# A change to a kernel

A Trainium2 kernel in Tile. Each change is traced through the code before it is run; then its result is given, and at the end why.

## The inputs

From the reference program:

~~~python
D_MODEL = 4096
BATCH = 1
SEQ = 256
DEPTH = 1
MIX_WIDTH = D_MODEL
ML_HEADS = 8
ML_DV = MIX_WIDTH // 2 // ML_HEADS
ML_DQK = ML_DV // 2
ML_WIDTH = ML_HEADS * ML_DV
ML_QK_WIDTH = ML_HEADS * ML_DQK
ML_CHUNK = 64
ML_CONV = 4
NSA_HEADS = 16
NSA_HD = (MIX_WIDTH - ML_WIDTH) // NSA_HEADS
NSA_GROUPS = 4
NSA_HPG = NSA_HEADS // NSA_GROUPS
NSA_WIDTH = NSA_HEADS * NSA_HD
NSA_KV_WIDTH = NSA_GROUPS * NSA_HD
CMP_STRIDE = 16
CMP_LEN = 2 * CMP_STRIDE
CMP_HIDDEN = 2 * NSA_HD
SEL_LEN = 64
SEL_TOPK = 16
SEL_QBLOCK = 64
WIN = 512
WIN_QBLOCK = 128
N_BRANCH = 3
REL_BUCKETS = 32
REL_MAX_DIST = 128
PLE_DIM = 256
EPS = 1e-6
NEG_INF = -1e30
FORCE_SCORE = 1e4
IN_SPLITS = (ML_QK_WIDTH, ML_QK_WIDTH, ML_WIDTH, ML_WIDTH, ML_WIDTH, ML_HEADS, ML_HEADS,
             NSA_WIDTH, NSA_KV_WIDTH, NSA_KV_WIDTH, NSA_KV_WIDTH, NSA_KV_WIDTH,
             NSA_KV_WIDTH, NSA_KV_WIDTH, NSA_HEADS * N_BRANCH, NSA_WIDTH)
IN_WIDTH = sum(IN_SPLITS)
_drawn_inputs = setup_inputs
def setup_inputs(seed: int = 0) -> dict:
    key = jax.random.key(seed)
    ks = jax.random.split(key, 20)
    L = DEPTH
    def nrm(k, shape, s):
        return s * jax.random.normal(k, shape, jnp.float32)
    return {
        'x': nrm(ks[0], (BATCH, SEQ, D_MODEL), 1.0),
        'p': nrm(ks[1], (DEPTH, BATCH, SEQ, PLE_DIM), 1.0),
        'norm_w': 1.0 + nrm(ks[2], (L, D_MODEL), 0.05),
        'w_in': nrm(ks[3], (L, D_MODEL, IN_WIDTH), D_MODEL ** -0.5),
        'ml_conv_w': nrm(ks[4], (L, ML_CONV, 2 * ML_QK_WIDTH), ML_CONV ** -0.5),
        'ml_i_bias': nrm(ks[5], (L, ML_HEADS), 0.1),
        'ml_f_bias': 3.0 + nrm(ks[6], (L, ML_HEADS), 0.5),
        'ml_head_norm_w': 1.0 + nrm(ks[7], (L, ML_HEADS, ML_DV), 0.05),
        'nsa_q_norm_w': 1.0 + nrm(ks[8], (L, NSA_HD), 0.05),
        'nsa_k_norm_w': 1.0 + nrm(ks[9], (L, N_BRANCH, NSA_HD), 0.05),
        'cmp_pe_k': nrm(ks[10], (L, CMP_LEN, NSA_HD), 0.1),
        'cmp_pe_v': nrm(ks[11], (L, CMP_LEN, NSA_HD), 0.1),
        'cmp_k_w1': nrm(ks[12], (L, CMP_LEN * NSA_HD, CMP_HIDDEN), (CMP_LEN * NSA_HD) ** -0.5),
        'cmp_k_w2': nrm(ks[13], (L, CMP_HIDDEN, NSA_HD), CMP_HIDDEN ** -0.5),
        'cmp_v_w1': nrm(ks[14], (L, CMP_LEN * NSA_HD, CMP_HIDDEN), (CMP_LEN * NSA_HD) ** -0.5),
        'cmp_v_w2': nrm(ks[15], (L, CMP_HIDDEN, NSA_HD), CMP_HIDDEN ** -0.5),
        'rel_bias': nrm(ks[16], (REL_BUCKETS, NSA_HEADS), 0.5),
        'w_out': nrm(ks[17], (L, MIX_WIDTH, D_MODEL), MIX_WIDTH ** -0.5),
        'ple_proj': nrm(ks[18], (L, PLE_DIM, D_MODEL), PLE_DIM ** -0.5),
        'ple_gate': nrm(ks[19], (L, D_MODEL, D_MODEL), D_MODEL ** -0.5),
    }
def setup_inputs(seed=0):
    import zlib
    import numpy as np
    out = dict(_drawn_inputs(seed))
    spreads = {}
    factors = {'ml_i_bias': 64.0,
     'ml_head_norm_w': 5.669,
     'nsa_q_norm_w': 8.0,
     'nsa_k_norm_w': 8.0,
     'cmp_pe_k': 8.0,
     'cmp_pe_v': 5.381,
     'rel_bias': 6.063}
    for name, (base, spread) in spreads.items():
        noise = np.random.default_rng([zlib.crc32(name.encode()), seed]).standard_normal(out[name].shape)
        drawn = base * np.exp(spread * noise) if base else spread * noise
        out[name] = __import__('jax').numpy.asarray(drawn.astype(out[name].dtype))
    for name, factor in factors.items():
        out[name] = (out[name] * factor).astype(out[name].dtype)
    return out
~~~

## The kernel

This version passes the check below. Parts that the changes do not touch are left out, as marked.

~~~python
from collections import deque
from contextlib import ExitStack
import numpy as np
import concourse.bass as bass
import concourse.tile as tile
from concourse import mybir
from concourse._compat import with_exitstack
from concourse.masks import make_identity
F32 = mybir.dt.float32
F32R = mybir.dt.float32r
AF = mybir.ActivationFunctionType
OP = mybir.AluOpType
AX = mybir.AxisListType
S = 256
D = 4096
EPS = 1e-6
NEG = -1e30
NCMP = 15
HD = 128
COLS = {"kc": 10256, "vc": 10768, "ks": 11280, "vs": 11792, "kw": 12304, "vw": 12816}
COLS.update({f"nq{i}": 8208 + 512 * i for i in range(4)})
COLS.update({f"mq{i}": 512 * i for i in range(2)})
COLS.update({f"mk{i}": 1024 + 512 * i for i in range(2)})
COLS.update({f"mv{i}": 2048 + 512 * i for i in range(4)})
GATES = [("nz", 0), ("nz", 1), ("mz", 0), ("mo", 0), ("mz", 1), ("mo", 1)]
GATE0 = {"nz": 13376, "mz": 6144, "mo": 4096}
PAIRS = [("kc", "vc"), ("ks", "kw"), ("vs", "vw"), ("mv0", "mv1"), ("mv2", "mv3")]
# ... lines 28 to 35 stand in the diff
    p = [("C", k) for k in head]
    for m, k in zip(mixed, between):
        ms = m if isinstance(m, tuple) else (m,)
        p += [("a", x) for x in ms] + [("C", k)] + [("c", x) for x in ms]
    return p + [("C", k) for k in tail]
def _seq(*items):
    p = []
    for x in items:
        if "/" in x:
            x, *q = x.split("~")
            m, k = x.split("/")
            p += [("qa", int(i)) for i in q]
            p += _plan((), (int(m),), (int(k),), ())
            p += [("qc", int(i)) for i in q]
        else:
            p.append(("C", int(x)))
    return p
PROJ = [("p", 0), ("p", 1)]
FULL = _plan((0,), (3, 5, 7, 9, 11, 13, 1), (2, 4, 6, 8, 10, 12, 14), (15,))
SHIFT = _plan((0,), MIXED, (1, 2, 4, 6, 8, 10), (12, 14, 15))
PLANS = {g: FULL for g in (-5, -4, -3, -2, 1, 2)}
PLANS[P1] = _plan(range(9), (9, 11, 13), (10, 12, 14), (15,))
PLANS[P2] = _plan((0, 1, 2, 4), (9, 11, 13, 3, 5), (6, 7, 8, 10, 12), (14, 15))
PLANS[P3] = _plan((0, 1, 2, 4, 6), (9, 11, 5, 13, 3), (7, 8, 10, 12, 14), (15,))
PLANS[P4] = _plan((0,), (9, 11, 13, 3, 5, 7, 1), (2, 4, 6, 8, 10, 12, 14), (15,))
PLANS[P5] = _plan((0, 1, 2, 4), (3, 9, 5, 11, 7), (6, 8, 10, 12, 13), (14, 15))
PLANS[-6] = _plan((0, 1, 2, 3, 4, 5, 6, 8), (7, 9, 13), (10, 11, 12), (14, 15))
PLANS[-5] = _plan((0,), (7, 9, 13, 11, 3, 5, 1), (2, 4, 6, 8, 10, 12, 14), (15,))
PLANS[1] = _plan((0,), (9, 11, 13, 3, 5, 7, 1), (2, 4, 6, 8, 10, 12, 14), (15,))
HOMES = {
    "u": {9: ("nat2", 0), 11: ("nat2", 1), 13: ("nat3", 0), 7: ("nat3", 1), 3: ("a", 0), 5: ("a", 1), 1: ("qt", None)},
    "w": {9: ("nat1", 0), 11: ("nat1", 1), 3: ("b", 0), 5: ("b", 1), 13: ("a", 0), 7: ("a", 1)},
    "x": {9: ("sq", None), 11: ("pt", None), 3: ("qt", None), 5: ("qt", None), 1: ("b", 0), 15: ("b", 1)},
    "y": {3: ("qt", None), 5: ("qt", None), 7: ("sq", None), 13: ("pt", None), 9: ("b", 0), 11: ("b", 1), 1: ("a", 0),
          15: ("a", 1)},
}
HOMES["r"] = HOMES["y"]
# ... lines 73 to 79 stand in the diff
PLANS[7] = _plan((0,), (), (), ()) + PROJ + _plan((), MIXED, (1, 2, 4, 6, 8, 10), (12, 14, 15))
class Acc:
    def __init__(self, n):
        self.n, self.i, self.t = n, 0, None
@with_exitstack
def hymba_block(ctx: ExitStack, tc: tile.TileContext, a, out: bass.AP):
    nc = tc.nc
    MM = nc.tensor.matmul
    cp = ctx.enter_context(tc.tile_pool(name="consts", bufs=1))
    sm_ = ctx.enter_context(tc.tile_pool(name="smalls", bufs=1))
    wk = ctx.enter_context(tc.tile_pool(name="work", bufs=1))
    psp = ctx.enter_context(tc.tile_pool(name="psum", bufs=1, space=bass.MemoryType.PSUM))
    drp = ctx.enter_context(tc.tile_pool(name="dram", bufs=1, space=bass.MemoryType.DRAM))
    ctx.enter_context(tc.manual_schedule())
    def bank(bset, i, shape):
        if bset:
            return side(i, shape)
        return psp.tile(shape, F32, tag=f"mm{i // 2}", name=f"mm{i // 2}", bufs=2)
    def side(i, shape):
        return psp.tile(shape, F32, tag=f"sd{i}", name=f"sd{i}")
    def utile(shape):
        return wk.tile(shape, F32, tag="u", name="u", bufs=3)
    def sqtile(shape):
        return wk.tile(shape, F32, tag="sq", name="sq")
    def stile(shape):
        return wk.tile(shape, F32, tag="s", name="s", bufs=3)
    def pttile(shape):
        return wk.tile(shape, F32, tag="pt", name="pt", bufs=2)
    def small(shape, tag, bufs=2):
        return sm_.tile(shape, F32, tag=tag, name=tag, bufs=bufs)
    later = deque()
    def const(name, shape):
        t = cp.tile(shape, F32, name=name + "_c")
        later.append(lambda: nc.sync.dma_start(t, a[name]))
        return t
    sm_.tile([128, 16], F32, name="pad")
    nw = cp.tile([128, 32], F32, name="nw")
    nc.scalar.dma_start(nw, a["nw"])
    warm = utile([128, 512])
    nc.vector.memset(warm, 0.0)
    nc.scalar.activation(warm[:, 0:1], warm[:, 1:2], AF.Copy)
    wps = side(3, [128, 512])
    for _ in range(2):
        MM(wps, warm[:, 128:256], warm, start=True, stop=True)
    idn = cp.tile([128, 128], F32, name="idn")
    make_identity(nc, idn)
    epst = cp.tile([128, 1], F32, name="epst")
    nc.gpsimd.memset(epst, EPS)
    ones = cp.tile([8, 128], F32, name="ones")
    nc.gpsimd.memset(ones, 1.0)
    rel33 = cp.tile([33, 16], F32, name="rel33")
    nc.gpsimd.memset(rel33, NEG)
    qnw = const("qnw", [128, 1])
    knw = const("knw", [128, 3])
    later.append(lambda: nc.sync.dma_start(rel33[0:32, :], a["rel"]))
    pe = const("pe", [128, 2, 32])
    gb = const("gbias", [8, 2])
    mask01 = const("mask01", [128, 2, NCMP])
    future = const("future", [128, 128])
    fold = const("fold", [128, 64])
    cwt = const("convw", [128, 16, 4])
    hnw = const("hnw", [128, 16])
    w2 = wk.tile([128, 4, 128], F32, tag="w2", name="w2")
    later.append(lambda: nc.sync.dma_start(w2, a["w2"]))
    rt = cp.tile([128, 2], F32, name="rt")
    cw = cp.tile([128, 3], F32, name="cw")
    biasc = cp.tile([128, 23, 16], F32, name="biasc")
    nc.gpsimd.memset(biasc[:, 0:8], NEG)
    gi = cp.tile([128, 2, 64], F32, name="gi")
    sg = cp.tile([128, 2, 48], F32, name="sg")
    kct = cp.tile([128, 4, NCMP], F32, name="kct")
    vcmp = []
    mrow = cp.tile([8, 256], F32, name="mrow")
    gt = cp.tile([128, 3, 8], F32, name="gt")
    em = cp.tile([128, 2, 8], F32, name="em")
    hss = cp.tile([128, 2, 8], F32, name="hss")
    rr = cp.tile([128, 2, 8], F32, name="rr")
    mrow_d = drp.tile([8, 256], F32, name="mrow_d")
    rext_d = drp.tile([16, 384], F32, name="rext_d")
    rc_d = drp.tile([384, 16], F32, name="rc_d")
    cb_d = {kp: drp.tile([128, 2, 4, 128], F32R, name=f"cb_d{kp}") for kp in HOMES["u"]}
# ... lines 161 to 167 stand in the diff
        for queue in queues or (urgent, fifo):
            while queue:
                try:
                    next(queue[0])
                    return True
                except StopIteration:
                    queue.popleft()
        return False
    def step_dry(gens=dry):
        for g in list(gens):
            got = next(g, g)
            if got is g:
                gens.remove(g)
            elif got == "wait":
                continue
            return True
        return False
    def require(flag):
        n = 0
        while flag not in done:
            n += 1
            assert (step() or step_dry() or step_dry(sums_of_c)) and n < 10000, flag
    def rsqrt(dst, src, n):
        nc.scalar.activation(dst, src, AF.Sqrt, scale=1.0 / n, bias=epst[0:dst.shape[0]])
        nc.vector.reciprocal(dst, dst)
    def scaled(dst, ps, t, eng):
        if eng:
            nc.scalar.activation(dst, ps, AF.Copy, scale=rt[:, t:t + 1])
        else:
            nc.vector.tensor_scalar(dst, ps, rt[:, t:t + 1], None, op0=OP.mult)
    nat = [None] * 4
    def t_rms():
        ssq = small([128, 2, 4], "ssq")
        def load(j):
            nat[j] = wk.tile([128, 2, 1024], F32, tag=f"nat{j % 2}", name=f"xn{j}")
            nc.sync.dma_start(nat[j], a["x"][:, j * 1024:(j + 1) * 1024].rearrange("(t p) c -> p t c", p=128))
        while "x15" not in done:
            yield "wait"
        load(0)
        yield "wait"
        load(1)
        for j in range(4):
            for _ in range(2):
                yield "wait"
            for t in range(2):
                nc.scalar.activation(nat[j][:, t], nat[j][:, t], AF.Square, accum_out=ssq[:, t, j:j + 1])
                yield
            if j < 2:
                load(j + 2)
        ss = small([128, 2], "ss")
        nc.vector.tensor_reduce(ss, ssq, axis=AX.X, op=OP.add)
        yield
        rsqrt(rt, ss, D)
# ... lines 221 to 223 left out
    def t_onehot():
        held["oh"] = wk.tile([33, 864], F32, tag="sq", name="oh")
        nc.gpsimd.dma_start(held["oh"], a["onehot"])
        yield
    def t_tables():
        oh = held.pop("oh")
# ... lines 230 to 256 left out
    def t_c2(us):
        for kv in range(2):
            u = us[1 - kv]
            ct = wk.tile([128, 4, 256], F32, tag="qt", name="ct", bufs=2)
# ... lines 261 to 268 left out
    def t_xp():
        while "ct" not in done:
            yield "wait"
        for q in range(4):
            if q % 2 == 0:
                both_q = wk.tile([128, 2, 8, 120], F32, tag=f"nat{q // 2}", name="xq")
# ... lines 275 to 290 left out
    def t_small_a():
        st = held.pop("st")
# ... lines 293 to 300 left out
        dry.append(t_onehot())
# ... lines 302 to 354 left out
    def t_kk(us):
# ... lines 356 to 392 left out
        while "cmp" not in done:
            yield
        for i, n in enumerate(("kh", "kl")):
            held[n] = wk.tile([128, 4, 2, 256], F32R, tag=f"nat{i}", name=n)
# ... lines 397 to 410 left out
    def t_cmp_b():
        hs = held.pop("hs")
# ... lines 413 to 440 left out
        for i, tag in enumerate(("vcmp", "w2")):
            vcmp.append(wk.tile([128, 4, 128], F32R, tag=tag, name="vcmp"))
# ... lines 443 to 454 left out
    unread = deque()
    def t_evac(ps, flag):
        held[flag] = evac_u(ps, flag)
        unread.append(flag)
        yield
    def t_nq(flag, g):
        u = held.pop(flag)
        yield from normed(u)
        pp = [transposed(u, 0), transposed(u, 1)]
        unread.remove(flag)
        yield
        qh, ql = (wk.tile([128, 4, 256], F32R, tag="qt", name=n, bufs=2) for n in ("qh", "ql"))
# ... lines 467 to 471 left out
        units = [(h, t) for h in range(4) for t in range(2)]
        tb = {}
        def load_tb(h):
            tb[h] = wk.tile([128, 256], F32, tag="tb", name="tb", bufs=3)
# ... lines 476 to 489 left out
        def compressed():
# ... lines 491 to 494 left out
            bd = cm["bd"] = wk.tile([128, 2, 4, 128], F32R, tag="sq", name="bd")
# ... lines 496 to 531 left out
        def scores(i):
            h, t = units[i]
# ... lines 534 to 543 left out
        def bias_max(i):
            h, t = units[i]
# ... lines 546 to 556 left out
        def coef(i):
            h, t = units[i]
# ... lines 559 to 563 left out
        def trans(i):
            h, t = units[i]
# ... lines 566 to 569 left out
        def copy_pt(i):
            h, t = units[i]
            ptb[i] = pttile([128, 2, t + 1, 128])
            nc.vector.tensor_copy(ptb[i].rearrange("p b s k -> p (b s) k"), psd[i][:, 0:2 * t + 2])
        def pv(i):
            h, t = units[i]
# ... lines 576 to 591 left out
        for i in range(11):
# ... lines 593 to 596 left out
            split_hi(now[0] + 1 + LOOK)
# ... lines 598 to 600 left out
            if i < 8:
                behind.append(lambda i=i: (coef(i), scale(i)))
            if i == 9:
                if g % 2 == 0:
                    nat[2 + g // 2] = wk.tile([128, 2, 1024], F32, tag=f"nat{2 + g // 2}", name=f"y{2 + g // 2}")
# ... lines 606 to 611 left out
    def t_mqk(flag, k, j):
        yield
        u = held.pop(flag)
        pp = [transposed(u, 0), transposed(u, 1)]
        unread.remove(flag)
# ... lines 617 to 630 left out
        r = wk.tile([128, 4, 256], F32, tag="qt", name="mqk", bufs=2)
# ... lines 632 to 634 left out
    def t_mlstm(j):
        q, k, v = held["m0"], held["m1"], held[f"mv{j}"]
        mbs = {}
        def load_m(hl):
            mbs[hl] = wk.tile([128, 2, 128], F32, tag="tb", name="mb", bufs=3)
# ... lines 640 to 643 left out
        y = nat[j] = wk.tile([128, 2, 1024], F32, tag=f"nat{j}", name=f"y{j}")
        yield
        st = [{} for _ in range(4)]
# ... lines 647 to 650 left out
        def decay(hl):
            h, mb = 4 * j + hl, mbs.pop(hl)
# ... lines 653 to 696 left out
    def new_stat(c):
        sh[c] = wk.tile([128, 4, 256], F32R, tag=f"sh{c}", name=f"sh{c}")
        sl[c] = wk.tile([128, 4, 256], F32R, tag=f"sl{c}", name=f"sl{c}")
    cb = {}
    def mixed_tiles(kp, which):
        tag, i = HOMES[which][kp]
        if tag == "pt":
            return [wk.tile([128, 4, 128], F32R, tag="pt", name="cb", bufs=2) for _ in range(2)]
        if i is None:
            t = wk.tile([128, 2, 4, 128], F32R, tag=tag, name="cb", **({"bufs": 2} if tag == "qt" else {}))
        else:
            if (which, tag) not in held:
                held[which, tag] = wk.tile([128, 2, 2, 4, 128], F32R, tag=tag, name="cb")
            t = held[which, tag][:, i]
        return t[:, 0], t[:, 1]
    def t_fetch(kps, flag, after=None):
        while after and after not in done:
            yield "wait"
        for kp in kps:
# ... lines 716 to 720 left out
    def t_mix(kps, flag, after=None, gap=0):
        f = {}
        while after and after not in done:
            yield "wait"
        for i in range(len(kps) + 1):
# ... lines 726 to 737 left out
            for _ in range(1 + gap):
# ... lines 739 to 742 left out
            for _ in range(1 + gap):
# ... lines 744 to 747 left out
    def t_stat(chunks, weighted, bset=1, pace=2, pause=0):
# ... lines 749 to 806 left out
        under_way, waiting = deque(), deque(chunks)
        while under_way or waiting:
            for _ in range(len(under_way)):
                g = under_way.popleft()
                if next(g, g) is not g:
                    under_way.append(g)
            if waiting and pause <= 0 and waiting[0][2] in done:
                g = chunk(*waiting.popleft())
                next(g)
                under_way.append(g)
# ... lines 817 to 819 left out
    units = []
    def gemm_unit(src, mm, pre=None, post=None, kind="wide"):
        units.append(dict(src=src, mm=mm, pre=pre, post=post, kind=kind))
    ngroup = [0]
    evq = []
    def wide_group(name, w, stat_flag, post, marks=None, after=None):
# ... lines 826 to 828 left out
        evq.append(flag)
        def start():
            if prev:
                require(prev)
            box["ps"] = [bank(0, 2 - 2 * (SINGLES.index(name) % 2), [128, 512]) for _ in range(2)]
# ... lines 834 to 856 left out
    def add(*gens):
        fifo.extend(gens)
# ... lines 859 to 861 left out
        if kk == 0:
            new_stat(c)
        x = xraw[c][:, kk]
        nc.scalar.activation(sh[c][:, kk], x, AF.Copy, scale=nw[:, k:k + 1])
        nc.vector.scalar_tensor_tensor(sl[c][:, kk], x, nw[:, k:k + 1], sh[c][:, kk],
                                       op0=OP.mult, op1=OP.subtract)
    def evac(ps, flag):
        while len(unread) > 1:
            assert step()
        urgent.append(t_evac(ps, flag))
    def p1_post(name):
        kind, i = name[:2], int(name[2:])
        def post(ps, flag):
            evac(ps, flag)
            if kind == "nq":
                add(t_nq(flag, i))
            else:
                add(t_mqk(flag, int(kind == "mk"), i))
            if name == "nq3":
                dry.append(t_fetch((9, 11), "w", "nq3"))
                dry.append(t_fetch((3, 5), "w", "nq3"))
            if name == "mk0":
                add(t_mlstm(0))
                dry.append(t_fetch((13, 7), "w", "ml0"))
        return post
    def small_group():
        flag = "ev_small"
        box = {}
        evq.append(flag)
        def pre():
            require(f"oth{P1}")
            box["ps"] = side(3, [128, 512])
        for u in range(4):
            def mm(hi, lo, u=u):
                for j in range(8):
                    c, k = divmod(8 * u + j, 4)
                    MM(box["ps"][:, 0:256], hi[:, j], sh[c][:, k], start=(u == 0 and j == 0), stop=False)
                    MM(box["ps"][:, 0:256], hi[:, j], sl[c][:, k], start=False, stop=(u == 3 and j == 7))
            gemm_unit(a["w_small"][u], mm, pre if u == 0 else None,
                      (lambda: urgent.append(t_fold(box["ps"], flag))) if u == 3 else None, kind="narrow")
    cbox = {}
    def cmp_unit(u):
        def pre():
            if u == 0:
                cbox["ps"] = side(3, [128, 256])
            if u % 4 == 0:
                require(f"xq{u // 4}")
        def mm(raw, _):
            o = cbox["ps"]
            for j in range(2):
                l = 2 * u + j
                for kv in range(2):
                    MM(o[64 * kv:64 * kv + 60], xq[l // 8][:, l % 8, 60 * kv:60 * kv + 60],
# ... lines 915 to 941 stand in the diff
        yield
        ph, pl = (wk.tile([128, 2, 256], F32R, tag=tag, name=n) for n, tag in (("ph", "w2"), ("pl", "vcmp")))
        nc.scalar.activation(ph, pr, AF.Copy)
        nc.vector.tensor_sub(pl, pr, ph)
        held["ph"], held["pl"] = ph, pl
        done.add("p")
        yield
    def load_x(g):
        nat[g] = wk.tile([128, 2, 1024], F32, tag=f"nat{g}", name=f"x1_{g}")
        nc.gpsimd.dma_start(nat[g], a["x"][:, g * 1024:(g + 1) * 1024].rearrange("(t p) c -> p t c", p=128))
    def t_x1_oth(g, oth):
        p1, q5, q6, p7 = (o.t for o in oth)
        nd = nat[g]
        x, v = stile([128, 512]), stile([128, 512])
        nc.scalar.activation(x, q6, AF.Copy)
        nc.vector.tensor_sub(v, p1, x)
        nc.vector.tensor_sub(x, q5, v)
        nc.vector.tensor_add(nd[:, 0, 0:512], p1, nd[:, 0, 0:512])
        yield
        nc.vector.tensor_add(nd[:, 1, 0:512], p7, nd[:, 1, 0:512])
        nc.vector.scalar_tensor_tensor(nd[:, 1, 512:1024], p7, -1.0, nd[:, 1, 512:1024], op0=OP.mult, op1=OP.add)
        done.add(f"oth{g}")
        yield
        nc.vector.tensor_add(nd[:, 1, 0:512], nd[:, 1, 0:512], v)
        nc.vector.tensor_add(nd[:, :, 512:1024], nd[:, :, 512:1024], x[:, None, :].to_broadcast([128, 2, 512]))
        done.add(f"mix{g}")
        yield
    def t_x1_own(g, own):
        while f"mix{g}" not in done:
            yield
        for j in range(2):
            for t in range(2):
                c = nat[g][:, t, 512 - 512 * j:1024 - 512 * j]
                nc.vector.tensor_add(c, own[t][j].t, c)
        done.add(f"own{g}")
        yield
    dst, same = {}, {}
    def t_in_oth(g, oth):
        p1, q5, q6, p7 = (o.t for o in oth)
        same[g] = (lambda x: x.rearrange("p (h d) -> p h d", d=256)) if g in (P4, P5) else (lambda x: x)
        f = same[g]
        if g in (P1, P2):
            us = held[f"u{g}"] = [utile([128, 2, 512]), utile([128, 2, 512])]
            d = dst[g] = lambda j, t: us[j][:, t]
        elif g == P3:
            kept = held["v"] = wk.tile([128, 2, 2, 512], F32, tag="b", name="vsw")
            d = dst[g] = lambda j, t: kept[:, t, 1 - j]
        else:
            n = g - P4
            mv = wk.tile([128, 2176 if n == 0 else 2080], F32, tag="ab"[n], name="mv")
            kept = held[f"mv{n}"] = mv[:, 0:2056].rearrange("p (t h d) -> p t h d", t=2, h=4)
            nc.gpsimd.memset(kept[:, :, :, 256:257], 1.0)
# ... lines 994 to 1005 left out
    def t_in_own(g, own):
        while f"mix{g}" not in done:
# ... lines 1008 to 1010 left out
        if g >= P3:
            tmp = [utile([128, 2, 512]), utile([128, 2, 512])]
            for j in range(2):
                for t in range(2):
                    nc.scalar.activation(tmp[j][:, t], own[t][j].t, AF.Copy, scale=rt[:, t:t + 1])
            done.add(f"own{g}")
# ... lines 1017 to 1022 left out
        else:
            for j in range(2):
                for t in range(2):
                    nc.vector.tensor_add(d(j, t), f(own[t][j].t), d(j, t))
            done.add(f"own{g}")
# ... lines 1028 to 1032 left out
        if g == P1:
            add(t_c2(held.pop(f"u{g}")), t_small_a())
            sums_of_c.append(t_xp())
            dry.append(t_mix((1,), "u", "xq3"))
        elif g == P2:
            add(t_tables(), t_kk(held.pop(f"u{g}")))
        elif g == P4:
            add(t_cmp_b(), t_small_b())
        elif g == P5:
            add(t_mlstm(1))
            dry.extend([t_fetch((9,), "x"), t_fetch((11, 3, 5, 1), "x", "ml1"), t_mix((15,), "x", "x0m")])
# ... lines 1044 to 1058 left out
    def t_out_own(g, own, us, pj, more):
        while f"mix{g}" not in done:
            yield
        x1 = nat[g - 4]
        if g == 7:
# ... lines 1064 to 1068 left out
            def gate(i):
                j, t, c = parts[i]
                w = view(i)[0]
                if i < 3:
                    nc.vector.tensor_add(w, own[t][j].t, w)
                elif i == 3:
                    nc.vector.tensor_add(us[1][:, 1], own[1][1].t, us[1][:, 1])
                else:
                    nc.vector.tensor_add(w, more.t[:, c], w)
                nc.scalar.activation(w, w, AF.Sigmoid)
            def times(i):
                j, t, c = parts[i]
                w = view(i)[0]
                nc.vector.tensor_tensor(w, w, pj[:, j, t, c], op=OP.mult)
            def plus(i):
                w, t, c0, c = view(i)
                n = c.stop - c.start
                nc.vector.tensor_add(w, w, x1[:, t, c0:c0 + n])
                nc.sync.dma_start(out[t * 128:(t + 1) * 128, 3072 + c0:3072 + c0 + n], w)
            for f, i in ((gate, 0), (times, 0), (plus, 0), (gate, 1), (times, 1), (gate, 2), (plus, 1), (times, 2), (gate, 3),
                         (plus, 2), (times, 3), (gate, 4), (plus, 3), (times, 4), (plus, 4)):
                f(i)
            done.add("own7")
            return
        for j in range(2):
            for t in range(2):
                nc.vector.tensor_add(us[j][:, t], own[t][j].t, us[j][:, t])
        done.add(f"own{g}")
        yield
        for j in range(2):
            u = us[j]
            nc.scalar.activation(u, u, AF.Sigmoid)
            nc.vector.tensor_tensor(u, u, pj[:, j], op=OP.mult)
            yield
            c0 = 512 - 512 * j
            nc.vector.tensor_add(u, u, x1[:, :, c0:c0 + 512])
            nc.gpsimd.dma_start(out[:, (g - 4) * 1024 + c0:(g - 4) * 1024 + c0 + 512].rearrange("(t p) c -> p t c", p=128), u)
            yield
    def t_gate_own(g, own, us):
        while f"mix{g}" not in done:
            yield
        for j in range(2):
            for t in range(2):
                nc.vector.tensor_add(us[j][:, t], own[t][j].t, us[j][:, t])
        done.add(f"own{g}")
        yield
        kind, i = GATES[g + 6]
        y = nat[2 + i] if kind == "nz" else nat[i]
        for j in range(2):
            u, c0 = us[j], 512 - 512 * j
            for t in range(2):
                nc.scalar.activation(u[:, t], u[:, t], AF.Sigmoid if kind == "mo" else AF.Silu, scale=rt[:, t:t + 1])
            yield
            if kind == "mo":
                for t in range(2):
                    for h in range(2):
# ... lines 1125 to 1130 stand in the diff
    def paired(x):
        return x.rearrange("p (b a) -> p a b", a=256)
    def emit(seq, half=None):
        for acc, s, m in seq:
            o = acc.t
            if half is not None:
                o, m = o[:, 256 * half:256 * half + 256], m[:, 128 * half:128 * half + 128]
            MM(o, s, m, start=acc.i == 0, stop=acc.i == acc.n - 1)
            acc.i += 1
    def pair_group(g, w, stat):
        plan = PLANS[g]
        bset = g % 2 if g >= -6 else 0
        mixset = "u" if g < P5 else "w" if g == P5 else stat
        before = evq[-2:]
        evq.extend([f"own{g}"] * 2)
        nC, nM = (sum(1 for kind, _ in plan if kind in x) for x in (("C",), ("a", "qa")))
        own = [[Acc(6 * nC + (0 if (t, j) == (1, 0) else 3 * nM)) for j in range(2)] for t in range(2)]
        more = [Acc(12)]
        oth = [Acc(3 * nM) for _ in range(4)]
        us, pj, raw, left, tail = [], {}, {}, {c: 2 for c in range(8)}, []
        def start():
            if g <= -6:
                for flag in before:
                    require(flag)
            else:
                require(f"oth{g - 1}")
            if g in (0, 4):
                require(f"{stat}1")
            for i, (t, j) in enumerate(((0, 0), (1, 0), (0, 1), (1, 1))):
                own[t][j].t = bank(bset, (i + 2 * (P1 < g <= -6)) % 4, [128, 512])
        def start_oth():
            if g < -6:
                while fifo:
                    step([fifo])
                shut[0] = f"oth{g}"
            else:
                require(f"own{g - 1}" if g > -6 else "ml1")
            require(f"{stat}7")
            if g >= 4:
                require(f"pj{g}")
            for i in range(4):
                oth[i].t = bank(1 - bset, i, [128, 512])
        def blocks(kp):
            c, b = kp // 2, 2 * (kp % 2)
            return lambda k, t: (sh[c][:, b + k, t * 128:(t + 1) * 128], sl[c][:, b + k, t * 128:(t + 1) * 128])
        def product(acc, st, hi, lo):
            hi, lo = paired(hi), paired(lo)
            return [(acc, st[0], hi), (acc, st[1], hi), (acc, st[0], lo)]
        def both(*products):
            emit([p for ps in zip(*products) for p in ps])
        def mixed(kp, i):
            s = mixset if (mixset, kp) in cb else "w"
            return cb[s, kp][0][:, i], cb[s, kp][1][:, i]
# ... lines 1184 to 1190 left out
        def finish(kp):
            if g in (-1, 3):
                left[kp // 2] -= 1
                if not left[kp // 2]:
                    done.add(f"p{1 + (g == 3)}_{kp // 2}")
        first, first_a = [True], [True]
        def unit(src, split, mm, kp=None, opens=False, post=None):
# ... lines 1198 to 1206 left out
            units.append(dict(src=src, mm=mm, pre=pre, post=post, kind="pair", split=split))
        def sums(kp, k):
            r0, r = raw[kp]
            if k == 0:
                nc.vector.tensor_add(r0[:, 1], r0[:, 1], r0[:, 0])
                nc.vector.tensor_add(r0[:, 0], r0[:, 0], r[:, 0])
            else:
                nc.vector.tensor_add(r[:, 0], r[:, 0], r0[:, 1])
                nc.vector.tensor_add(r[:, 1], r[:, 1], r[:, 0])
        opened = deque()
        def split_and_sum(r, kp=None):
# ... lines 1218 to 1221 left out
        def c_unit(kp, k, last):
            split = split_and_sum
            def mm(hi, lo):
                bl = blocks(kp)
                if last:
                    tail.append((bl, k, hi, lo))
                    if len(tail) < (4 if g == 7 else 2):
                        return
                    if g < -6:
                        for j in range(2):
                            for bl, k_, hi, lo in tail:
                                both(*(product(own[t][j], bl(k_, t), hi[:, j], lo[:, j]) for t in range(2)))
                        return
                    more[0].t = bank(1 - bset, 0, [128, 512])
                    for acc, t, j, h in ((own[0][0], 0, 0, None), (own[1][0], 1, 0, None), (own[0][1], 0, 1, None),
                                         (own[1][1], 1, 1, 0), (more[0], 1, 1, 1)):
# ... lines 1238 to 1240 left out
                for j in range(2):
                    both(*(product(own[t][j], bl(k, t), hi[:, j], lo[:, j]) for t in range(2)))
# ... lines 1243 to 1246 left out
        def a_units(kp, summed=False):
            def split1(r):
                raw[kp] = [r]
# ... lines 1250 to 1252 left out
            def split2(r):
                if summed:
                    return split_all(r)
                raw[kp].append(r)
                opened.extend(((kp, 0), (kp, 1)))
# ... lines 1258 to 1260 left out
            def mm2(hi, lo):
                both(product(own[0][0], mixed(kp, 2), hi[:, 0], lo[:, 0]),
                     product(own[0][1], blocks(kp)(1, 0), hi[:, 1], lo[:, 1]))
            unit(w[kp, 0][:, 1:2] if summed else w[kp, 0], split1, mm1, kp, True)
            unit(w[kp, 1], split2, mm2, kp, True)
        def c_units(kp, last, summed=False):
# ... lines 1267 to 1269 left out
            def mm2(hi, lo):
                both(product(oth[2], mixed(kp, 0), hi[:, 0], lo[:, 0]),
                     product(own[1][1], blocks(kp)(1, 1), hi[:, 1], lo[:, 1]))
            def post():
                finish(kp)
                if last:
                    urgent.append(t_in_oth(g, oth) if g < -6 else t_x1_oth(g, oth) if 0 <= g < 4 else t_out_oth(g, oth, us))
                    if g in (-1, 3):
                        new_activations(g, range(2), 0)
            if summed:
                for i, (mm, f) in enumerate(((mm1, None), (mm2, post))):
                    unit(sum_d[g, kp][:, 2 * i:2 * i + 2], split_and_sum, mm, post=f)
            else:
                unit(None, lambda _: split_and_sum(raw[kp][0], kp), mm1)
                unit(None, lambda _: split_and_sum(raw[kp][1], kp), mm2, post=post)
        def p_unit(j):
            box = {}
            def pre():
                require("p")
                require(f"own{g - 1}")
# ... lines 1290 to 1300 left out
            def t_pj():
                if j == 0:
                    pj[0] = wk.tile([128, 2, 2, 512], F32, tag="a", name="pj")
# ... lines 1304 to 1308 left out
            units.append(dict(src=a["ple_proj"][2 * (g - 4) + 1 - j], mm=mm, pre=pre, post=lambda: (urgent.append(t_pj()), step([urgent])),
                              kind="pair", split=lambda r: split_all(r)))
        marks = max(i for i, (kind, _) in enumerate(plan) if kind in ("c", "qc"))
        for i, (kind, kp) in enumerate(plan):
            if kind == "C":
# ... lines 1314 to 1318 left out
            elif kind == "a":
                a_units(kp)
            elif kind == "c":
                c_units(kp, i == marks)
            elif kind == "qa":
                a_units(kp, True)
            elif kind == "qc":
                c_units(kp, i == marks, True)
            else:
                p_unit(kp)
            if i == (6 if g == 0 else 2) and 0 <= g < 4:
                after = units[-1]["post"]
                def late(after=after):
                    if after:
                        after()
                    require("y5" if g == 0 else "y7")
                    load_x(g)
                units[-1]["post"] = late
        fin = units[-1]["post"]
        def end():
            if fin:
                fin()
            if g < -6:
                urgent.append(t_in_own(g, own))
                require(f"own{g}")
            elif g < 0:
                urgent.append(t_gate_own(g, own, us))
            elif g < 4:
                urgent.append(t_x1_own(g, own))
            else:
                urgent.append(t_out_own(g, own, us, pj[0], more[0]))
            if g in (-1, 3):
                new_activations(g, range(2, 8), 1)
            if g == 1:
                add(t_p())
        units[-1]["post"] = end
        units[-1]["late"] = g < -6
    done.update(f"x{c}" for c in range(8))
    done.update(f"u{c}" for c in range(8))
    done.update(f"w{c}" for c in range(8))
    done.update(("x3m", "x6m"))
    def single(name):
        wide_group(name, a["w_in"][SINGLES.index(name)], None, p1_post(name))
    for g in (P1, P2, P3, P4):
        pair_group(g, a["w_ip"][g - P1], "x")
        if g == P1:
            small_group()
    for name in SINGLES:
        single(name)
    pair_group(P5, a["w_ip"][P5 - P1], "x")
    for g in range(-6, 0):
        pair_group(g, a["w_gate"][g + 6], "x")
    for g in range(4):
        pair_group(g, a["w_out"][g], "y")
# ... lines 1373 to 1379 stand in the diff
                xraw[n // 2] = utile([128, 4, 256])
# ... lines 1381 to 1395 stand in the diff
    def split_all(r, keep=False):
        hi, lo = split_tiles()
        nc.scalar.activation(hi, r, AF.Copy)
        nc.vector.tensor_sub(lo, r, hi)
        if not keep:
            release(r)
        return hi, lo
    def split_one(r):
        hi, lo = split_tiles()
        nc.scalar.activation(hi[:, 0], r[:, 1], AF.Copy)
        nc.vector.tensor_sub(lo[:, 0], r[:, 1], hi[:, 0])
        return hi, lo
    def split_hi(n):
        if n < N and units[n]["kind"] == "wide":
            r = raws.pop(n)
            ahead[n] = (r, *split_tiles())
            nc.scalar.activation(ahead[n][1], r, AF.Copy)
    def split(n):
        if n in ahead:
            r, hi, lo = ahead.pop(n)
            nc.vector.tensor_sub(lo, r, hi)
            release(r)
            splits[n] = (hi, lo)
            return
        r = raws.pop(n, None)
        if n == 0:
            hi, lo = split_tiles()
            for j in range(2):
                split_x(j)
                nc.scalar.activation(hi[:, j], r[:, j], AF.Copy)
                nc.vector.tensor_sub(lo[:, j], r[:, j], hi[:, j])
            splits[n] = (hi, lo)
            release(r)
            return
        if n < 16:
            split_x(2 * n)
            split_x(2 * n + 1)
            if n == 15:
                done.add("x15")
        if units[n]["kind"] == "raw":
            splits[n] = (r, None)
        elif units[n]["kind"] == "narrow":
            hl = wk.tile([128, 8, 128], F32R, tag="whi", name="whl", bufs=LOOK + 1)
            nc.scalar.activation(hl[:, :, 0:64], r, AF.Copy)
            nc.vector.tensor_sub(hl[:, :, 64:128], r, hl[:, :, 0:64])
            splits[n] = (hl, None)
            release(r)
        elif units[n]["kind"] == "pair":
            splits[n] = units[n]["split"](r)
        else:
            splits[n] = split_all(r)
# ... lines 1447 to 1453 stand in the diff
    sums_of_c.extend([t_mix((11,), "u", "x15"), t_sums()])
    for n in range(LOOK):
        split(n)
        load_some()
    for n in range(N):
        un, now[0] = units[n], n
        late = un.get("late")
        if n + LOOK < N and not late:
            split(n + LOOK)
        while behind:
            behind.popleft()()
        load_some()
        if un["pre"]:
            un["pre"]()
        hl = splits.pop(n)
        un["mm"](*hl)
        if un["kind"] == "raw":
            release(hl[0])
        if un["post"]:
            un["post"]()
        if late:
            split(n + LOOK)
        if n >= 3:
            step([urgent])
            if shut[0] is None or shut[0] in done:
                step([fifo])
            step_dry()
            step_dry(sums_of_c)
    while step() or step_dry():
        pass
def _bucket(dist):
    n = np.maximum(dist, 0)
    nf = np.maximum(n, 1).astype(np.float32)
    large = 16 + (np.log(nf / np.float32(16)) / np.float32(np.log(8.0)) * np.float32(16)).astype(np.int32)
    return np.where(n < 16, n, np.minimum(large, 31))
def _onehot():
    d = np.concatenate([np.arange(384) - 128, np.arange(480) - 255])
    o = np.zeros((33, d.size), np.float32)
    o[np.where(d < 0, 32, _bucket(d)), np.arange(d.size)] = 1.0
    return o
def _halves(w):
    return w.reshape(*w.shape[:-1], 256, 2).swapaxes(-1, -2).reshape(w.shape)
def _blocks(w, cols):
    k = w.shape[0]
    o = np.empty((len(cols), k // 256, 128, 2, 512), w.dtype)
    for g, c in enumerate(cols):
        b = w[:, c:c + 512]
        o[g] = _halves(b.reshape(k // 256, 2, 128, 512).transpose(0, 2, 1, 3))
    return o
def _pairs(w):
    return _halves(w.reshape(16, 2, 128, -1, 2, 512)[:, :, :, :, ::-1].transpose(3, 0, 1, 2, 4, 5))
def _layout(i):
    x = i["x"][0]
    w_in = i["w_in"][0]
    wide = [512 * n for n in range(8)]
# ... lines 1509 to 1511 left out
    ar = {
# ... lines 1513 to 1519 left out
        "ple_proj": _blocks(i["ple_proj"][0], wide)[:, 0],
# ... lines 1521 to 1540 left out
def kernel(**inputs):
# ... lines 1542 to 1545 left out
    args = {n: nc.dram_tensor(f"in_{n}", v.shape, mybir.dt.from_np(v.dtype), kind="ExternalInput").ap()
            for n, v in arrays.items()}
    out = nc.dram_tensor("out_x", (S, D), F32, kind="ExternalOutput").ap()
# ... lines 1549 to 1552 left out
~~~

## The check

Each version is built for the chip and then run in the instruction-level simulator with its race detector on. The run must end, and the outputs must be finite and agree with the reference within bounds. A version can fail by a data race, a semaphore race, a deadlock, NaN or inf, wrong values, a read of memory that it has not written, or a refusal by the build. The simulator fills memory that was never written with NaN and refuses most reads of bytes that still belong to an earlier tile. Tile gives a tile its slot at its first write; tiles of one tag take their slots in the order in which the code first writes them, while other ready work may be reordered; a deadlock over slots is found when the kernel is built.

## Change 1, to the kernel above

~~~diff
--- before.py
+++ after.py
@@ -28,8 +28,7 @@
 SINGLES = ["nq0", "nq1", "nq2", "nq3", "mq0", "mk0", "mq1", "mk1"]
 P1, P2, P3, P4, P5 = range(-11, -6)
 LOOK = 3
-RAWB, RAWS = 4, 2
-BUFS = {"raw": RAWB, "raws": RAWS}
+RAWB = 6
 MIXED = (3, 5, 7, 9, 11, 13)
 MORE = 1
 def _plan(head, mixed, between, tail):
@@ -73,7 +72,7 @@
 PLANS.update({g: _seq("0", "3/2", "5/4~13", "7/6", "9/8~1", "11/10", "15/12", "14") for g in (-4, -3, -2, 2)})
 PLANS[1] = _seq("0", "9/2", "11/4~13", "3/6", "5/8~7", "1/10", "15/12", "14")
 PLANS[-5] = _seq("0", "7/2", "9/4~13", "11/6", "3/8~5", "1/10", "15/12", "14")
-PLANS[-1] = PLANS[3] = _seq("0", "3/2", "5/4~1", "7/6", "9/8", "11/10~13", "12", "14", "15")
+PLANS[-1] = PLANS[3] = _seq("0", "3/2", "5/4", "7/6~1", "9/8", "11/10", "13/12", "14", "15")
 PLANS[0] = _plan((0, 1, 2, 3, 4, 5, 6), (9, 11, 13), (7, 8, 10), (12, 14, 15))
 PLANS[4] = PLANS[0][:7] + PROJ + PLANS[0][7:]
 PLANS.update({g: _plan((0,), (), (), ()) + PROJ + _plan((1,), MIXED, (2, 4, 6, 8, 10, 12), (14, 15)) for g in (5, 6)})
@@ -161,7 +160,7 @@
     sum_d = {(g, kp): drp.tile([128, 4, 512], F32, name=f"sum_d{g + 6}_{kp}")
              for g in range(-5, 4) for kind, kp in PLANS[g] if kind == "qa"}
     fifo, urgent, dry, sums_of_c = deque(), deque(), [], []
-    shut, free = [None], deque()
+    shut, held_raw = [None], [0]
     behind = deque()
     done = set()
     def step(queues=None):
@@ -915,27 +914,29 @@
                        raw[:, j, 256 * kv:256 * kv + 256], start=(l == 0), stop=(l == 31))
         gemm_unit(a["w1"][u], mm, pre, (lambda: urgent.append(t_cmp_a(cbox["ps"]))) if u == 15 else None, kind="raw")
     def t_sums():
-        while "own-8" not in done or free.count("raws") < RAWS:
+        while "own-8" not in done:
             yield "wait"
-        for _ in range(RAWS):
-            free.remove("raws")
         for g, kp in sum_d:
+            while held_raw[0] > RAWB - 2:
+                yield "wait"
+            held_raw[0] += 2
             w = a["w_gate"][g + 6] if g < 0 else a["w_out"][g]
-            r0, r = (wk.tile([128, 2, 512], F32, tag="raws", name="raws", bufs=RAWS) for _ in range(2))
+            r0, r = (wk.tile([128, 2, 512], F32, tag="raw", name="raws", bufs=RAWB) for _ in range(2))
             nc.sync.dma_start(r0, w[kp, 0])
             nc.sync.dma_start(r, w[kp, 1])
             for _ in range(4):
                 yield
             nc.vector.tensor_add(r0[:, 1], r0[:, 1], r0[:, 0])
+            yield
             nc.vector.tensor_add(r0[:, 0], r0[:, 0], r[:, 0])
+            nc.sync.dma_start(sum_d[g, kp][:, 0:2], r0)
             yield
             nc.vector.tensor_add(r[:, 0], r[:, 0], r0[:, 1])
+            yield
             nc.vector.tensor_add(r[:, 1], r[:, 1], r[:, 0])
-            yield
-            nc.sync.dma_start(sum_d[g, kp][:, 0:2], r0)
             nc.sync.dma_start(sum_d[g, kp][:, 2:4], r)
             yield
-        free.extend(["raws"] * RAWS)
+            held_raw[0] -= 2
     def t_p():
         pr = utile([128, 2, 256])
         nc.gpsimd.dma_start(pr, a["p"])
@@ -1125,6 +1126,8 @@
                         yc, n = y[:, t, c0 + 256 * h:c0 + 256 * h + 256], 4 * i + c0 // 256 + h
                         nc.vector.scalar_tensor_tensor(yc, yc, rr[:, t, n:n + 1], u[:, t, 256 * h:256 * h + 256],
                                                        op0=OP.mult, op1=OP.mult)
+                    if t == 0:
+                        yield
             else:
                 nc.vector.tensor_tensor(y[:, :, c0:c0 + 512], y[:, :, c0:c0 + 512], u, op=OP.mult)
             yield
@@ -1373,7 +1376,6 @@
     for g in range(4, 8):
         pair_group(g, a["ple_gate"][g - 4], "r")
     raws, splits, ahead = {}, {}, {}
-    free.extend(["raw"] * RAWB + ["raws"] * RAWS)
     def load(n):
         if n < 16:
             if n % 2 == 0:
@@ -1381,15 +1383,13 @@
                 nc.sync.dma_start(xraw[n // 2], a["xt"][n // 2])
         elif later:
             later.popleft()()
-        tag = "raw" if units[n]["kind"] == "wide" else free[0]
-        free.remove(tag)
-        raws[n] = wk.tile([128, 8, 64] if units[n]["kind"] == "narrow" else [128, 2, 512], F32, tag=tag, name="raw", bufs=BUFS[tag])
-        place[id(raws[n])] = (tag, raws[n])
+        raws[n] = wk.tile([128, 8, 64] if units[n]["kind"] == "narrow" else [128, 2, 512], F32, tag="raw", name="raw", bufs=RAWB)
+        held_raw[0] += 1
         half = units[n]["kind"] == "pair" and units[n]["src"].shape[1] == 1
         nc.sync.dma_start(raws[n][:, 1:2] if half else raws[n], units[n]["src"])
-    now, place = [0], {}
+    now = [0]
     def release(r):
-        free.append(place.pop(id(r))[0])
+        held_raw[0] -= 1
     def split_tiles():
         return (wk.tile([128, 2, 512], F32R, tag="whi", name="whi", bufs=LOOK + 1),
                 wk.tile([128, 2, 512], F32R, tag="wlo", name="wlo", bufs=LOOK + 1))
@@ -1447,7 +1447,7 @@
     N = len(units)
     loads = deque(n for n in range(N) if units[n]["src"] is not None)
     def load_some():
-        while loads and ("raw" in free if units[loads[0]]["kind"] == "wide" else free):
+        while loads and held_raw[0] < RAWB:
             load(loads.popleft())
     load_some()
     dry.extend([t_rms(), t_mix((9, 13), "u", "x15"), t_mix((3, 5, 7), "u", "own-11")])
~~~

### Trace

1. The diff, hunk by hunk.
   - Constants: `RAWB` goes from 4 to 6. `RAWS` and `BUFS` go.
   - `PLANS[-1]` and `PLANS[3]`: summed pair 13 becomes a mixed pair, and the mixed order and tail change.
   - State: `free` becomes the counter `held_raw`.
   - `t_sums`: it takes two slots of tag "raw" per pair instead of owning tag "raws". Its stores move and yields are added.
   - `t_gate_own`: one extra yield after t == 0 for kind "mo".
   - `load`, `release` and `load_some`: tag "raw" always, with one count limit of 6.

2. Space. A raw tile is [128, 2, 512] F32, 4096 bytes per partition. Before there were 4 + 2 slots, and now there are 6. The total is 24 KiB either way, so the growth is zero.

3. Plan strings. The old one was "0","3/2","5/4~1","7/6","9/8","11/10~13","12","14","15". The new one is "0","3/2","5/4","7/6~1","9/8","11/10","13/12","14","15".
   - Old pairs: C 0,2,4,6,8,10,12,14,15; mixed 3,5,7,9,11; summed 1,13.
   - New pairs: the same nine C, mixed 3,5,7,9,11,13, summed 1.
   - All 16 are covered once, with 7 a or qa items, so `nM` stays 7 and `nC` stays 9. The Acc totals agree.
   - The last item is still ("C",15). `marks` now falls on the c item of 13.
   - Is a mixed stationary for 13 present? `HOMES["u"]` holds 13 and `HOMES["y"]` holds 13, and `cb` is keyed by set and kp rather than by qa. That suspicion closes.
   - `sum_d` is built from PLANS, so (-1,13) and (3,13) vanish together with their readers.

4. The t_sums arithmetic. r0[1] += r0[0]; r0[0] += r[0]; then a store of r0; r[0] += r0[1]; r[1] += r[0]. The store of r0 now precedes the two r additions. Those additions read r0[:, 1] and write only r, so the stored r0 bytes are already final. The values match the old ones, and Tile orders the DMA behind the vector writes.

5. The extra yield in `t_gate_own`. After t == 0 the generator pauses between two halves that touch disjoint y[:, t]. `u` stays a live tile. `own{g}` was added to `done` earlier, so no bank is freed late by it. A reader of y, such as a new "y" activation, is stepped in each trip after one step of the urgent queue, as before. Its exact requirement lies in unprinted lines. This place shows no fault.

6. Counter balance. `load` adds 1 and `release` subtracts 1. `t_sums` adds 2 and later subtracts 2. The main loop keeps at least 4 slots while t_sums holds 2, as it did before with `RAWB = 4`. Can `split(n + LOOK)` find no raw? The share left to the main loop is no smaller than before, so this adds no new starvation of the weight loads.

7. Can t_sums ever get its two slots? The guard is `while held_raw[0] > RAWB - 2: yield "wait"`, so the counter must be 4 or less when t_sums is stepped. `load_some` runs `while loads and held_raw[0] < RAWB: load(...)`, so while any load is left it returns only at held_raw == 6.

8. A main loop trip in the wide SINGLES, after "own-8" is done.
   - Start: held 6.
   - `split(n + LOOK)` releases one: 5.
   - `load_some()` loads one: 6.
   - pre, mm, post, then `step_dry(sums_of_c)`: t_sums tests 6 > 4 and yields "wait".
   - `split_hi` moves a raw into `ahead` without a release, so it does not lower the count.

9. The exceptional trips.
   - A "raw" kind unit: `release(hl[0])` comes after mm, so 6 becomes 5, and 5 > 4 waits. The next trip's `load_some` refills it.
   - The `late` unit of P4: `require("own-8")` inside its post runs at held 6. Afterwards `split(n + LOOK)` releases one wide raw: 5, and 5 > 4 waits.
   - The late unit of P5 is the same, with at most one release.
   - A pair unit with src None releases in its split, before `load_some`, which refills from later units.
   - Steps inside `require` come from pre or post, also after `load_some`.
   No printed path brings two releases between `load_some` and the t_sums test. The bodies at 1198-1260 are partly left out, so a release inside an mm there cannot be excluded, though the printed ones all sit in splits.

10. What the old code did at this point. "raws" slots could not be taken by a wide unit (`"raw" in free if ... "wide"`), so both drained during SINGLES and `free.count("raws") < RAWS` turned false. The change removes exactly that reservation.

11. Who then writes sum_d? Only t_sums does. Its readers are the summed units: `sum_d[g, kp]` data is fetched by `load`, `nc.sync.dma_start(raws[n]..., units[n]["src"])`, starting with sum_d[-5, 13] from "9/4~13" (the c side names `sum_d[g, kp][:, 2 * i:2 * i + 2]`). `load` holds no test for completion of the sums. As loads stay queued until the last ple_gate units, t_sums first passes its guard only when `loads` is empty, long after groups -5 to 3 have fetched their sums. Those fetches are traced before any write of the DRAM tile, so Tile has no write to order them behind.

12. Would t_sums keep going once started? At the end of a pair it subtracts 2 and tests again in the same resume, so at most 4 remain and it re-acquires. The trouble is only the first acquisition. The DVE subtract and ACT copy of the fetched half would also spread NaN to the gates, but the DMA read is met earlier.

13. Weighing. The slot total, plan coverage, sum arithmetic and extra yield hold. The shared counter is refilled to 6 before every test for 4 or less, so the sums are expected never to be written before `sum_d[-5, 13]` is loaded. This would first show as a read of DRAM that was never written. The builder might refuse the read of an unwritten tile, and an unseen release in the omitted lines could let the version pass. Both rank lower.

Verdict before the run: it reads memory that it has not written, or goes out of bounds (chance of passing: 14 in 100).

### Result

The version produced NaN or inf.

~~~text
NonfiniteError: sum_d1_13_123 has 131072 nan elements, 100%
~~~

## Trying a fix

Steps 7 to 11 found this fault. `sum_d1_13` is `sum_d[-5, 13]`; the 131072 NaN elements, 100%, are 128 x 2 x 512, one fetched half. A repair must stop `load_some` from refilling the slots for which `t_sums` waits.

~~~diff
--- before.py
+++ after.py
@@ -161,5 +161,5 @@
              for g in range(-5, 4) for kind, kp in PLANS[g] if kind == "qa"}
     fifo, urgent, dry, sums_of_c = deque(), deque(), [], []
-    shut, held_raw = [None], [0]
+    shut, held_raw, sums_want = [None], [0], [0]
     behind = deque()
     done = set()
@@ -918,6 +918,8 @@
             yield "wait"
         for g, kp in sum_d:
+            sums_want[0] = 2
             while held_raw[0] > RAWB - 2:
                 yield "wait"
+            sums_want[0] = 0
             held_raw[0] += 2
             w = a["w_gate"][g + 6] if g < 0 else a["w_out"][g]
@@ -1448,5 +1450,5 @@
     loads = deque(n for n in range(N) if units[n]["src"] is not None)
     def load_some():
-        while loads and held_raw[0] < RAWB:
+        while loads and held_raw[0] + sums_want[0] < RAWB:
             load(loads.popleft())
     load_some()
~~~

Once `own-8` is done, `t_sums` asks for 2, the loads drain from 6 to 4 within about two wide trips, and it acquires. Four weight tiles stay, as before the change. Its 14 pairs take 8 resumes each, 112, against 128 wide trips before P5. Live tiles of tag "raw" stay at most 6, and SBUF space is unchanged. The new place of mixed pair 13 could still hide a fault in left-out lines, which is the main risk. Chance of passing: 80 in 100.

The patched version passed the check.

The run confirms that reserving two slots ends the starvation, so the patch cures the fault; it was not run on a chip. It gives up up to two loads ahead while `t_sums` waits. The new plans and extra yields passed with it but were not tested alone. The forecast's 128 wide trips rest on the left-out `wide_group` body. `load` still has no test for a finished sum, so a completion flag there would replace reliance on pacing.

## Why change 1 failed

The rule comes from the code: a waiter that needs `held_raw[0]` at 4 or less is never served by a pool whose other taker refills it to 6 before each test, with at most one release in between. The kernel before the change was protected by tag "raws", which wide units could not take.

A chip would be harmed: it would multiply stale DRAM bytes (not run).

The trace in hindsight. The forecast named the right fault, but under another heading: the check filed it as NaN, not as a read of unwritten memory, so the form expected in the verdict and in step 13 was missed. Steps 7 to 9 decided it, and step 11 followed it to the tile that the message names. Steps 5 and 9 rested partly on left-out lines. Step 3 closed its suspicion about pair 13 on an incomplete ground: group -1 has the set "x", `HOMES["x"]` holds no 13, and `mixed` then falls back to the set "w", which does; `HOMES["y"]` serves only group 3, and `HOMES["u"]` neither. The failing run settles the doubt in step 13 that the builder might refuse the read, and that an unseen release might let the version pass. The plan coverage of step 3 and the extra yield of step 5 also stand in the patched version, which passed.

To carry over. When a reserved buffer tag is merged into a shared counter, compare the value at which the greedy taker stops with the value the other waiter needs, at the exact point of each trip where the waiter is stepped. Then check whether readers of the waiter's output test for its completion.
